# A change to a kernel

A Trainium2 kernel in Tile. Each change is traced through the code before it is run; then its result is given, and at the end why.

## The inputs

From the reference program:

~~~python
D_MODEL = 1024
BATCH = 1
SEQ = 256
DEPTH = 2
HEAD_DIM = 64
BLOCK = 128
RMS_EPS = 1e-6
SWA_Q_HEADS = 8
SWA_KV_HEADS = 2
SWA_WINDOW = 128
FOX_HEADS = 8
SSM_EXPAND = 2
SSM_D_INNER = SSM_EXPAND * D_MODEL
SSM_HEAD_DIM = 64
SSM_HEADS = SSM_D_INNER // SSM_HEAD_DIM
SSM_GROUPS = 4
SSM_STATE = 128
SSM_CONV = 4
SSM_CHUNK = 128
D_FF = 2816
N_ATTN_LAYERS = (DEPTH + 1) // 2
N_SSM_LAYERS = DEPTH // 2
SWA_Q_W = SWA_Q_HEADS * HEAD_DIM
SWA_KV_W = SWA_KV_HEADS * HEAD_DIM
FOX_W = FOX_HEADS * HEAD_DIM
ATTN_SPLITS = np.cumsum([SWA_Q_W, SWA_KV_W, SWA_KV_W, FOX_W, FOX_W, FOX_W]).tolist()
ATTN_IN_W = SWA_Q_W + 2 * SWA_KV_W + 3 * FOX_W + FOX_HEADS
ATTN_OUT_W = SWA_Q_W + FOX_W
SSM_BC_W = SSM_GROUPS * SSM_STATE
SSM_CONV_W = SSM_D_INNER + 2 * SSM_BC_W
SSM_IN_W = SSM_D_INNER + SSM_CONV_W + SSM_HEADS
kernel_name = "hybrid_swa_fox_mamba2_macaron"
_first_inputs = setup_inputs
_narrow_inputs = setup_inputs
~~~

The reference program's inputs, by name, type and shape:

~~~text
x: float32 [1, 256, 1024]
ffn1_norm: float32 [2, 1024]
ffn1_w_gate: float32 [2, 1024, 2816]
ffn1_w_up: float32 [2, 1024, 2816]
ffn1_w_down: float32 [2, 2816, 1024]
mix_norm: float32 [2, 1024]
ffn2_norm: float32 [2, 1024]
ffn2_w_gate: float32 [2, 1024, 2816]
ffn2_w_up: float32 [2, 1024, 2816]
ffn2_w_down: float32 [2, 2816, 1024]
attn_w_in: float32 [1, 1024, 2312]
attn_forget_bias: float32 [1, 8]
swa_q_norm: float32 [1, 64]
swa_k_norm: float32 [1, 64]
swa_sinks: float32 [1, 8]
fox_q_norm: float32 [1, 64]
fox_k_norm: float32 [1, 64]
attn_w_out: float32 [1, 1024, 1024]
ssm_w_in: float32 [1, 1024, 5152]
ssm_conv_w: float32 [1, 4, 3072]
ssm_conv_b: float32 [1, 3072]
ssm_dt_bias: float32 [1, 32]
ssm_a_log: float32 [1, 32]
ssm_d_skip: float32 [1, 32]
ssm_norm: float32 [1, 2048]
ssm_w_out: float32 [1, 2048, 1024]
~~~

## The kernel

This version passes the check below.

~~~python
from contextlib import ExitStack, nullcontext
import concourse.bass as bass
import concourse.tile as tile
from concourse import mybir
from concourse.masks import make_identity
from concourse._compat import with_exitstack
F32 = mybir.dt.float32
F32R = mybir.dt.float32r
AF = mybir.ActivationFunctionType
ALU = mybir.AluOpType
AX = mybir.AxisListType
P = 128
S = 256
D = 1024
KT = D // P
DFF = 2816
NFT = DFF // P
HD = 64
EPS = 1e-6
BIG = 1.0e30
NB = 8
RAW = 4
PF = 4
TAIL = 4
L_N0, L_N1, L_NX = 6.5, 3.0, 16.5
HIGH = 300
WARM = 6
CONV = 0
L_HEAD, L_FG, L_SM, L_PT = 7.0, 20.0, 5.0, 2.5
L_DT, L_GATE, L_S0, L_S1, L_S2, L_S3, L_SD, L_RT = 18.0, 7.0, 2.0, 6.0, 1.0, 2.0, 6.0, 2.0
WIN = 3
C_FL = 0
C_DT = C_FL + KT * 32
C_CW = C_DT + KT * 32
C_CB = C_CW + 24 * 4
C_QA = C_CB + 24
C_KA = C_QA + 1
C_QF = C_KA + 1
C_KF = C_QF + 1
C_FB = C_KF + 1
C_DB = C_FB + 1
C_AL = C_DB + 1
NSM = C_AL + 1
HK = NFT - 2
DOWN = [(c, k) for k0, k1 in ((0, HK), (HK, NFT)) for c in range(2) for k in range(k0, k1)]
START = [(b, k) for k in range(KT - 2) for b in range(4)]
START += [(b, k) for b in range(4) for k in range(KT - 2, KT)]
DOWN += [(c, k) for c in range(2, KT) for k in range(NFT)]
class Weights:
    def __init__(self, nc, raw, hl, src):
        self.nc, self.raw, self.hl, self.src = nc, raw, hl, src
        self.n = src.shape[0]
        self.loaded = self.split = self.next = self.freed = 0
        self.raws, self.parts = {}, {}
    def load(self, upto):
        while self.loaded < min(upto, self.n):
            t = self.raw.tile([P, 1024], F32, tag="raw", name="raw")
            if self.loaded:
                self.nc.sync.dma_start(t, self.src[self.loaded])
            self.raws[self.loaded] = t
            self.loaded += 1
    def convert(self):
        u = self.split
        self.load(u + RAW)
        w = self.raws.pop(u)
        hi = self.hl.tile([P, 1024], F32R, tag="hi", name="hi")
        lo = self.hl.tile([P, 1024], F32R, tag="lo", name="lo")
        self.split += 1
        self.parts[u] = (hi, lo)
        n = 1024 if u > 1 else 512 if u else 256
        for c in range(0, 1024, n):
            if c == 512:
                yield
            cs = slice(c, c + n)
            self.nc.scalar.copy(hi[:, cs], w[:, cs])
            self.nc.vector.tensor_tensor(lo[:, cs], w[:, cs], hi[:, cs].bitcast(F32), ALU.subtract)
        yield
    def ahead(self, upto):
        upto = min(upto, self.freed + NB, self.n)
        while self.split < upto:
            for _ in self.convert():
                pass
    def take(self):
        u = self.next
        self.next += 1
        self.ahead(u + 1 + PF)
        assert u < self.split
        return self.parts.pop(u)
    def free(self, n=1):
        self.freed += n
@with_exitstack
def tile_trunk(ctx, tc, x, wp, sm, gains, ssm_norm, sinks, dskip, out):
    nc = tc.nc
    V, A, G, T = nc.vector, nc.scalar, nc.gpsimd, nc.tensor
    cp = ctx.enter_context(tc.tile_pool(name="cp", bufs=1))
    raw = ctx.enter_context(tc.tile_pool(name="rawp", bufs=RAW))
    hl = ctx.enter_context(tc.tile_pool(name="hlp", bufs=NB))
    st = ctx.enter_context(tc.tile_pool(name="stp", bufs=4))
    ps = ctx.enter_context(tc.tile_pool(name="psp", bufs=4, space=bass.MemoryType.PSUM))
    pt = ctx.enter_context(tc.tile_pool(name="ptp", bufs=2, space=bass.MemoryType.PSUM))
    pb_ = ctx.enter_context(tc.tile_pool(name="pbp", bufs=2, space=bass.MemoryType.PSUM))
    dr = ctx.enter_context(tc.tile_pool(name="drp", bufs=1, space=bass.MemoryType.DRAM))
    def bank():
        return ps.tile([P, 512], F32, tag="mm", name="mm")
    def sbank():
        return pb_.tile([P, 512], F32, tag="sb", name="sb")
    def tbank():
        return pt.tile([P, 512], F32, tag="tp", name="tp")
    h = cp.tile([P, KT, S], F32, name="h")
    gn = cp.tile([P, 6 * KT], F32, name="gn")
    smt = cp.tile([P, NSM], F32, name="smt")
    W = Weights(nc, raw, hl, wp)
    nc.scalar.dma_start(gn, gains)
    W.load(1)
    for c0, c1 in ((0, 256), (256, 1024)):
        nc.sync.dma_start(W.raws[0][:, c0:c1], wp[0, :, c0:c1])
    for k0, k1 in ((0, 1), (1, 2), (2, 4), (4, 6), (6, 8)):
        nc.scalar.dma_start(h[:, k0:k1, :], x[:, k0:k1, :])
    W.load(RAW)
    idle = cp.tile([P, P], F32, name="idle")
    V.memset(idle, 0.0)
    warm = tbank()
    for _ in range(WARM):
        T.matmul(warm[:, 0:P], idle, idle, start=True, stop=True)
    ident = cp.tile([P, P], F32, name="ident")
    make_identity(nc, ident)
    mhalf = cp.tile([P, 8], F32, name="mhalf")
    V.memset(mhalf, -0.5)
    one2 = cp.tile([P, 2], F32, name="one2")
    V.memset(one2, 1.0)
    A.activation(one2, one2, AF.Copy)
    xhl = cp.tile([P, KT, 2, S], F32R, name="xhl")
    xh, xl = xhl[:, :, 0, :], xhl[:, :, 1, :]
    bg, due, deps = [], {}, {}
    now = [0.0]
    def step(g):
        try:
            due[g] = now[0] + (next(g) or 0.0)
        except StopIteration:
            if g in bg:
                bg.remove(g)
    def post(*gens, delay=0.0, after=()):
        for g in gens:
            due[g] = now[0] + delay
            deps[g] = after
            bg.append(g)
    def tick(dt):
        now[0] += dt
        ready = [g for g in bg if not any(d in bg for d in deps[g])]
        for g in ready[:WIN]:
            if due[g] <= now[0]:
                step(g)
    def need(*gens):
        for g in gens:
            if g in bg:
                need(*deps[g])
            while g in bg:
                step(g)
    def split_evac(dh, dl, src):
        i = A.copy(dh, src)
        V.tensor_tensor(dl, src, dh.bitcast(F32), ALU.subtract)
        return i
    def rstd_of(ssq, n, add=None):
        r = st.tile([P, n], F32, tag="rstd", name="rstd")
        if add is None:
            G.tensor_scalar(r, ssq, EPS, None, ALU.add)
        else:
            G.tensor_scalar(r, ssq, add, EPS, ALU.add, ALU.add)
        G.tensor_tensor(r, r, mhalf[:, 0:n], ALU.pow)
        return r
    sqa = cp.tile([P, S], F32, name="sqa")
    rn = {}
    def refresh(k, norm, sq=True):
        g = gn[:, norm * KT + k : norm * KT + k + 1]
        i = A.activation(xh[:, k, :], h[:, k, :], AF.Copy, scale=g)
        V.scalar_tensor_tensor(xl[:, k, :], h[:, k, :], g, xh[:, k, :].bitcast(F32),
                               ALU.mult, ALU.subtract)
        if sq:
            squares(k)
        return i
    def squares(k):
        q = cp.tile([P, S], F32, tag="sq", name="sqb", bufs=3) if k else sqa
        A.activation(q, h[:, k, :], AF.Square, scale=1.0 / 32.0)
        if k:
            G.tensor_tensor(sqa, sqa, q, ALU.add)
    def norm_job(high=HIGH):
        b = tbank()
        for t in range(2):
            for e in range(2):
                c = t * P + e * 64
                T.matmul(b[e * 64 : e * 64 + 64, 2 * t : 2 * t + 2], sqa[:, c : c + 64], one2,
                         start=True, stop=True)
        with tc.high_priority(offset=high) if high else nullcontext():
            r = st.tile([P, 2], F32, tag="rn", name="rn")
            V.tensor_scalar(r, b[:, 0:4:2], EPS, None, ALU.add)
            G.tensor_tensor(r, r, mhalf[:, 0:2], ALU.pow)
        yield L_N1
        b = tbank()
        for t in range(2):
            T.matmul(b[:, t * P : (t + 1) * P], r[:, t : t + 1].broadcast_to([P, P]), ident,
                     start=True, stop=True)
        with tc.high_priority(offset=high) if high else nullcontext():
            rB = cp.tile([P, S], F32, tag="rB", name="rB", bufs=2)
            A.copy(rB, b[:, 0:S])
        rn[0], rn[1] = r, rB
        yield
    def post_norm(delay=L_N0, high=HIGH):
        j = norm_job(high)
        post(j, delay=delay)
        return j
    def rb2():
        return rn[1][:, None, :].broadcast_to([P, 2, S])
    def pairs(acc):
        return acc.rearrange("p (k c) -> p k c", k=2)
    def mm_a(acc, sh, sl_, wh, wl, start, stop):
        T.matmul(acc, sh, wh, start=start, stop=False)
        T.matmul(acc, sh, wl, start=False, stop=False)
        T.matmul(acc, sl_, wh, start=False, stop=stop)
    def mm_b(acc, wh, wl, mh, ml, start, stop):
        T.matmul(acc, wh, mh, start=start, stop=False)
        T.matmul(acc, wh, ml, start=False, stop=False)
        T.matmul(acc, wl, mh, start=False, stop=stop)
    def chunk(nk=2, nu=4):
        accs = [bank(), bank()]
        n = 1024 // nk
        for j in range(nu):
            wh, wl = W.take()
            for t in range(2):
                ts_ = slice(t * P, (t + 1) * P)
                for i in range(nk):
                    k = j * nk + i
                    ws = slice(i * n, (i + 1) * n)
                    mm_a(accs[t][:, 0:n], xh[:, k, ts_], xl[:, k, ts_], wh[:, ws], wl[:, ws],
                         k == 0, k == KT - 1)
                tick(1.3)
            W.free()
        return accs
    def pair_t(first=False):
        acc = bank()
        us = [None, None]
        runs = [(0, 0, 6), (1, 0, 6), (0, 6, 8), (1, 6, 8)] if first else [(0, 0, 8), (1, 0, 8)]
        for q, k0, k1 in runs:
            if us[q] is None:
                us[q] = W.take()
            wh, wl = us[q]
            for k in range(k0, k1):
                ks = slice(k * P, (k + 1) * P)
                mm_b(acc[:, q * S : (q + 1) * S], wh[:, ks], wl[:, ks], xh[:, k, :], xl[:, k, :],
                     (q, k) == (0, 0), (q, k) == (1, KT - 1))
                if k % 2:
                    tick(0.65)
            if k1 == KT:
                W.free()
        return acc
    def proj_out(order, hi_of, lo_of, norm, before=None):
        accs = [bank() for _ in range(4)]
        n = len(order)
        def mm(u, i, b):
            k = order[i]
            for e in range(2):
                c = slice((2 * b + e) * P, (2 * b + e + 1) * P)
                mm_b(accs[b][:, e * S : (e + 1) * S], u[0][:, c], u[1][:, c], hi_of(k), lo_of(k),
                     i == 0 and e == 0, i == n - 1 and e == 1)
            tick(0.65)
        for i in range(n - TAIL):
            if before is not None:
                before(i)
            u = W.take()
            for b in range(4):
                mm(u, i, b)
            W.free()
        if before is not None:
            for i in range(n - TAIL, n):
                before(i)
        us = [W.take() for _ in range(TAIL)]
        for b in range(4):
            for q, i in enumerate(range(n - TAIL, n)):
                mm(us[q], i, b)
                if b == 3:
                    W.free()
            with tc.high_priority(offset=HIGH):
                hv = h[:, 2 * b : 2 * b + 2, :].rearrange("p k c -> p (k c)")
                V.tensor_tensor(hv, accs[b], hv, ALU.add)
                refresh(2 * b, norm)
                refresh(2 * b + 1, norm)
        return post_norm()
    def run(u, blocks):
        def cut(j):
            return slice(j * P, (j + 1) * P)
        for acc, j, m, first, _ in blocks:
            T.matmul(acc, u[0][:, cut(j)], m.rearrange("p e c -> p (e c)"), start=first, stop=False)
            tick(0.23)
        for acc, j, m, _, last in blocks:
            T.matmul(acc[:, 0:S], u[1][:, cut(j)], m[:, 0, :], start=False, stop=last)
            tick(0.12)
    def column(acc):
        run(W.take(), [(acc, k, xhl[:, k], k == 0, k == KT - 1) for k in range(KT)])
        W.free()
    def ffn(nj, norm, ready=3):
        with tc.tile_pool(name="ffp", bufs=1, reuse_waits="tile") as fp:
            ht = fp.tile([P, NFT, 2, S], F32R, name="ht")
            def total(acc, tag):
                b_ = fp.tile([P, S], F32, tag="lo" + tag, name="lo" + tag, bufs=2)
                A.copy(b_, acc[:, S : 2 * S])
                t_ = fp.tile([P, S], F32, tag="sum" + tag, name="sum" + tag, bufs=4)
                V.tensor_tensor(t_, acc[:, 0:S], b_, ALU.add)
                return t_
            def gate(s_):
                V.tensor_tensor(s_, s_, rn[1], ALU.mult)
                A.activation(s_, s_, AF.Silu)
                V.tensor_tensor(s_, s_, rn[1], ALU.mult)
            def up(f, t_, s_):
                V.tensor_tensor(t_, t_, s_, ALU.mult)
                split_evac(ht[:, f, 0, :], ht[:, f, 1, :], t_)
            accs = [sbank(), sbank(), bank(), bank()]
            for n in range(0, len(START), 4):
                if n % 8 == 0:
                    u = W.take()
                run(u, [(accs[b], (n + j) % 8, xhl[:, k], k == 0, k == KT - 1)
                        for j, (b, k) in enumerate(START[n : n + 4])])
                if n % 8 == 4:
                    W.free()
                for b, k in START[n : n + 4]:
                    if k == KT - 1:
                        accs[b] = total(accs[b], "gu"[b % 2])
            late = [(0, accs[0], accs[1]), (1, accs[2], accs[3])]
            def finish():
                q, a, b = late.pop(0)
                gate(a)
                up(q, b, a)
            for f in range(2, NFT):
                g_, u_ = bank(), bank()
                column(g_)
                if f == ready:
                    need(nj)
                if f >= ready and late:
                    finish()
                s_ = total(g_, "g")
                ahead = not late
                if ahead:
                    gate(s_)
                column(u_)
                t_ = total(u_, "u")
                if ahead:
                    up(f, t_, s_)
                else:
                    late.append((f, s_, t_))
                    if f >= ready:
                        finish()
                if f == 10 and norm == 1:
                    nc.sync.dma_start(smt, sm)
            accs, blocks = {}, []
            for n, (d, k) in enumerate(DOWN):
                if n % 8 == 0:
                    u = W.take()
                if k == 0:
                    accs[d] = bank()
                blocks.append((accs[d], n % 8, ht[:, k], k == 0, k == NFT - 1))
                if n % 8 == 7 or k == NFT - 1:
                    run(u, blocks)
                    blocks = []
                if n % 8 == 7:
                    W.free()
                if k == NFT - 1:
                    with tc.high_priority(offset=HIGH):
                        for e in range(2):
                            V.scalar_tensor_tensor(h[:, d, :], accs[d][:, e * S : (e + 1) * S], 0.5,
                                                   h[:, d, :], ALU.mult, ALU.add)
                        if norm is None:
                            nc.sync.dma_start(out[:, d, :], h[:, d, :])
                        else:
                            refresh(d, norm)
            return None if norm is None else post_norm()
    def split_small(pool, c0, n, tag, bufs):
        a = pool.tile([P, 2, n], F32R, tag=tag, name="wsm", bufs=bufs)
        A.copy(a[:, 0, :], smt[:, c0 : c0 + n])
        V.tensor_tensor(a[:, 1, :], smt[:, c0 : c0 + n], a[:, 0, :].bitcast(F32), ALU.subtract)
        return a[:, 0, :], a[:, 1, :]
    def small_proj(w2):
        acc = bank()
        o = acc[0:32, 0:S]
        wh, wl = w2
        for k in range(KT):
            ksl = slice(k * 32, (k + 1) * 32)
            T.matmul(o, wh[:, ksl], xh[:, k, :], start=(k == 0), stop=False)
            T.matmul(o, wh[:, ksl], xl[:, k, :], start=False, stop=False)
            T.matmul(o, wl[:, ksl], xh[:, k, :], start=False, stop=(k == KT - 1))
        return o
    def log1p_exp(q, xb):
        l, e, u = q
        A.activation(e, xb, AF.Abs)
        i = A.activation(e, e, AF.Exp, scale=-1.0)
        V.tensor_scalar(u, e, 1.0, None, ALU.add)
        A.activation(l, u, AF.Ln)
        V.scalar_tensor_tensor(e, u, 1.0, e, ALU.subtract, ALU.subtract)
        V.reciprocal(u, u)
        V.tensor_tensor(e, e, u, ALU.mult)
        V.tensor_tensor(l, l, e, ALU.subtract)
        return i
    def attention(nj, norm):
        with ExitStack() as es:
            ap = es.enter_context(tc.tile_pool(name="atp", bufs=1, reuse_waits="tile"))
            kfT = ap.tile([P, 4, S], F32, name="kfT")
            qfT = ap.tile([P, 4, S], F32, name="qfT")
            qaT = ap.tile([P, 4, S], F32, name="qaT")
            kaT = ap.tile([P, 2, S], F32, name="kaT")
            vf = ap.tile([P, 2, 512], F32, name="vf")
            va = ap.tile([P, 2, P], F32, name="va")
            oh = ap.tile([P, 8, S], F32R, name="oh")
            ol = ap.tile([P, 8, S], F32R, name="ol")
            fbc = ap.tile([P, 8, S], F32, name="fbc")
            nb0 = ap.tile([P, 8, P], F32, name="nb0")
            fq = ap.tile([P, 2, 32], F32, name="fq")
            snk = ap.tile([P, 8], F32, name="snk")
            msk = ap.tile([P, 2, P], F32, name="msk")
            wfl = split_small(ap, C_FL, KT * 32, "wfl", 1)
            nc.sync.dma_start(snk, sinks.partition_broadcast(P))
            V.memset(msk, 0.0)
            G.affine_select(out=msk[:, 0, :], in_=msk[:, 0, :], pattern=[[1, P]],
                            compare_op=ALU.is_ge, fill=BIG, base=-1, channel_multiplier=-1)
            G.affine_select(out=msk[:, 1, :], in_=msk[:, 1, :], pattern=[[-1, P]],
                            compare_op=ALU.is_ge, fill=BIG, base=0, channel_multiplier=1)
            def head_norm(acc, nh, dst, gcol, t, dup=1):
                w = nh * HD
                sq = ap.tile([P, 512], F32, tag="sq", name="sq", bufs=2)
                A.activation(sq[:, 0:w], acc[:, 0:w], AF.Square, scale=rs8[:, t : t + 1])
                ssq = st.tile([P, 8], F32, tag="hss", name="hss")
                V.tensor_reduce(ssq[:, 0:nh], sq[:, 0:w].rearrange("p (n d) -> p n d", n=nh),
                                AX.X, ALU.add)
                r = rstd_of(ssq[:, 0:nh], nh)
                G.tensor_scalar(r, r, rn[0][:, t : t + 1], None, ALU.mult)
                av = acc[:, 0:w].rearrange("p (n d) -> p n d", n=nh)
                hv = ap.tile([P, 512], F32, tag="hv", name="hv", bufs=2)
                for q in range(dup):
                    o_ = hv[:, 0 : w * dup].rearrange("p (n q d) -> p n q d", n=nh, q=dup)[:, :, q, :]
                    V.tensor_tensor(o_, av, r[:, :, None].broadcast_to([P, nh, HD]), ALU.mult)
                yield L_HEAD
                b = tbank()
                nt = w * dup // P
                for k in range(nt):
                    T.transpose(b[:, k * P : (k + 1) * P], hv[:, k * P : (k + 1) * P], ident)
                A.activation(dst[:, 0:nt, t * P : (t + 1) * P],
                             b[:, 0 : nt * P].rearrange("p (k c) -> p k c", k=nt),
                             AF.Copy, scale=smt[:, gcol : gcol + 1])
                yield
            def forget(acc):
                q = ap.tile([32, 4, S], F32, name="fq4")
                xb, l, lf, one = (q[:, i, :] for i in range(4))
                V.tensor_tensor(xb, acc, rn[1][0:32, :], ALU.mult)
                V.tensor_scalar(xb, xb, smt[0:32, C_FB : C_FB + 1], None, ALU.add)
                log1p_exp((l, lf, one), xb)
                V.scalar_tensor_tensor(lf, xb, 0.0, l, ALU.min, ALU.subtract)
                G.memset(one, 1.0)
                cum = xb
                V.tensor_tensor_scan(cum, one, lf, 0.0, ALU.mult, ALU.add)
                scr = dr.tile([8, S], F32, name="scr_f")
                nc.sync.dma_start(scr, cum[0:8, :])
                nc.sync.dma_start(fbc, scr[None, :, :].partition_broadcast(P))
                yield L_FG
                b = tbank()
                for t in range(2):
                    T.transpose(b[:, t * 32 : (t + 1) * 32], cum[:, t * P : (t + 1) * P],
                                ident[0:32, 0:32])
                V.tensor_copy(fq, b[:, 0:64].rearrange("p (t c) -> p t c", t=2))
                yield
                for dst, src in ((nb0, fbc[:, :, 0:P]), (fbc[:, :, P:S], fbc[:, :, P:S])):
                    G.affine_select(out=dst, in_=src, pattern=[[0, 8], [-1, P]],
                                    compare_op=ALU.is_ge, fill=BIG, base=0, channel_multiplier=1)
                yield
            def attend(fox, t, pairs):
                K = P * (t + 1)
                npr = len(pairs)
                qT = qfT if fox else qaT
                sc = [sbank(), sbank()]
                for q, j in enumerate(pairs):
                    for e in range(2):
                        rs = slice(e * HD, e * HD + HD)
                        kT_ = kfT[rs, j, 0:K] if fox else kaT[rs, j // 2, 0:K]
                        T.matmul(sc[e][:, q * K : (q + 1) * K], qT[rs, j, t * P : (t + 1) * P],
                                 kT_, start=True, stop=True)
                nh = 2 * npr
                pb = ap.tile([P, 2, 512], F32, tag="pb", name="pb", bufs=2)
                mx = st.tile([P, 2, 4], F32, tag="mx", name="mx")
                den = st.tile([P, 2, 4], F32, tag="den", name="den")
                for e in range(2):
                    sv = sc[e][:, 0 : npr * K].rearrange("p (n k) -> p n k", n=npr)
                    pv = pb[:, e, 0 : npr * K].rearrange("p (n k) -> p n k", n=npr)
                    if fox:
                        h0 = 2 * pairs[0] + e
                        nb = (fbc if t else nb0)[:, h0 : h0 + 2 * npr - 1 : 2, :]
                    else:
                        nb = msk.rearrange("p a b -> p (a b)")[:, None, S - K : S].broadcast_to([P, npr, K])
                    V.scalar_tensor_tensor(pv, sv, 0.125, nb, ALU.mult, ALU.subtract)
                for e in range(2):
                    pv = pb[:, e, 0 : npr * K].rearrange("p (n k) -> p n k", n=npr)
                    V.tensor_reduce(mx[:, e, 0:npr], pv, AX.X, ALU.max)
                if not fox:
                    h0 = 2 * pairs[0]
                    sk = snk[:, h0 : h0 + nh].rearrange("p (n e) -> p e n", e=2)
                    V.tensor_tensor(mx[:, :, 0:npr], mx[:, :, 0:npr], sk, ALU.max)
                nm = st.tile([P, 2, 4], F32, tag="nm", name="nm")
                if fox:
                    h0 = 2 * pairs[0]
                    fv = fq[:, t, h0 : h0 + nh].rearrange("p (n e) -> p e n", e=2)
                    V.tensor_tensor(mx[:, :, 0:npr], mx[:, :, 0:npr], fv, ALU.add)
                    V.tensor_tensor(nm[:, :, 0:npr], fv, mx[:, :, 0:npr], ALU.subtract)
                else:
                    V.tensor_scalar(nm[:, :, 0:npr], mx[:, :, 0:npr], -1.0, None, ALU.mult)
                for e in range(2):
                    for q in range(npr):
                        pq = pb[:, e, q * K : (q + 1) * K]
                        A.activation(pq, pq, AF.Exp, bias=nm[:, e, q : q + 1],
                                     accum_out=den[:, e, q : q + 1])
                if not fox:
                    es_ = st.tile([P, 2, 4], F32, tag="es", name="es")
                    V.tensor_tensor(es_[:, :, 0:npr], sk, mx[:, :, 0:npr], ALU.subtract)
                    A.activation(es_[:, :, 0:npr], es_[:, :, 0:npr], AF.Exp)
                    V.tensor_tensor(den[:, :, 0:npr], den[:, :, 0:npr], es_[:, :, 0:npr], ALU.add)
                rd = st.tile([P, 2, 4], F32, tag="rd", name="rd")
                V.reciprocal(rd[:, :, 0:npr], den[:, :, 0:npr])
                pv = pb[:, :, 0 : npr * K].rearrange("p e (n k) -> p e n k", n=npr)
                V.tensor_tensor(pv, pv, rd[:, :, 0:npr, None].broadcast_to([P, 2, npr, K]), ALU.mult)
                yield L_SM
                pT = ap.tile([P, 2, 512], F32, tag="pT", name="pT", bufs=2)
                for e in range(2):
                    b = tbank()
                    for k in range(npr * K // P):
                        T.transpose(b[:, k * P : (k + 1) * P], pb[:, e, k * P : (k + 1) * P], ident)
                    if e:
                        A.copy(pT[:, e, 0 : npr * K], b[:, 0 : npr * K])
                    else:
                        V.tensor_copy(pT[:, e, 0 : npr * K], b[:, 0 : npr * K])
                yield L_PT
                o = sbank()
                nk = K // P
                for q, j in enumerate(pairs):
                    for k in range(nk):
                        for e in range(2):
                            if fox:
                                c = (2 * j + e) * HD
                                v_ = vf[:, k, c : c + HD]
                            else:
                                v_ = va[:, k, (j // 2) * HD : (j // 2 + 1) * HD]
                            T.matmul(o[e * HD : (e + 1) * HD, q * P : (q + 1) * P], v_,
                                     pT[:, e, (q * nk + k) * P : (q * nk + k + 1) * P],
                                     start=(k == 0), stop=(k == nk - 1))
                kt0 = (4 if fox else 0) + pairs[0]
                split_evac(oh[:, kt0 : kt0 + npr, t * P : (t + 1) * P],
                           ol[:, kt0 : kt0 + npr, t * P : (t + 1) * P],
                           o[:, 0 : npr * P].rearrange("p (k c) -> p k c", k=npr))
                yield
            aqa = chunk()
            need(nj)
            rs8 = st.tile([P, 2], F32, tag="rs8", name="rs8")
            G.tensor_scalar(rs8, rn[0], 0.125, None, ALU.mult)
            qa_j = [head_norm(aqa[t], 8, qaT, C_QA, t) for t in range(2)]
            post(*qa_j)
            fg_j = forget(small_proj(wfl))
            post(fg_j)
            tick(2.6)
            aka = chunk(4, 2)
            for t in range(2):
                A.activation(va[:, t, :], aka[t][:, P : 2 * P], AF.Copy, scale=rn[0][:, t : t + 1])
            ka_j = [head_norm(aka[t], 2, kaT, C_KA, t, dup=2) for t in range(2)]
            post(*ka_j)
            swa = [attend(False, 0, [0, 1, 2, 3]), attend(False, 1, [0, 1]),
                   attend(False, 1, [2, 3])]
            akf = chunk()
            kf_j = [head_norm(akf[t], 8, kfT, C_KF, t) for t in range(2)]
            post(*kf_j)
            for j in kf_j:
                step(j)
            post(*swa, after=qa_j + ka_j)
            aqf = chunk()
            qf_j = [head_norm(aqf[t], 8, qfT, C_QF, t) for t in range(2)]
            post(*qf_j)
            for j in qf_j:
                step(j)
            avf = chunk()
            for t in range(2):
                A.activation(vf[:, t, :], avf[t], AF.Copy, scale=rn[0][:, t : t + 1])
            fd = qf_j + kf_j + [fg_j]
            fox = [attend(True, 0, [0, 1, 2, 3]), attend(True, 1, [0, 1]),
                   attend(True, 1, [2, 3])]
            need(*swa)
            post(*fox, after=fd)
            def before(i):
                if i >= 4:
                    need(*fox)
            return proj_out(list(range(8)), lambda k: oh[:, k, :], lambda k: ol[:, k, :],
                            norm, before)
    def ssm(nj, norm):
        with ExitStack() as es:
            sp = es.enter_context(tc.tile_pool(name="ssp", bufs=1, reuse_waits="tile"))
            CT = sp.tile([P, 4, S], F32, name="CT")
            BT = sp.tile([P, 4, S], F32, name="BT")
            yhl = {}
            db = sp.tile([P, 32], F32, name="db")
            dtn = sp.tile([P, 2, 32], F32, name="dtn")
            acn = sp.tile([P, 2, 32], F32, name="acn")
            nac = sp.tile([P, 2, 32], F32, name="nac")
            eac = sp.tile([P, 32], F32, name="eac")
            scr = dr.tile([32, S], F32, name="scr_a")
            wdt = split_small(sp, C_DT, KT * 32, "yb", 8)
            nc.sync.dma_start(db, dskip.partition_broadcast(P))
            def dts(acc):
                q = sp.tile([32, 4, S], F32, tag="yb", name="dq4", bufs=8)
                xb, l, ad, one = (q[:, i, :] for i in range(4))
                V.tensor_tensor(xb, acc, rn[1][0:32, :], ALU.mult)
                V.tensor_scalar(xb, xb, smt[0:32, C_DB : C_DB + 1], None, ALU.add)
                first = log1p_exp((l, ad, one), xb)
                V.scalar_tensor_tensor(xb, xb, 0.0, l, ALU.max, ALU.add)
                dT, ac = xb, l
                ea = sp.tile([32, 1], F32, name="ea")
                with tc.issue_after(first.ins):
                    A.activation(ea, smt[0:32, C_AL : C_AL + 1], AF.Exp)
                V.tensor_scalar(ad, dT, ea, -1.0, ALU.mult, ALU.mult)
                G.memset(one, 1.0)
                for c in range(2):
                    cs = slice(c * P, (c + 1) * P)
                    V.tensor_tensor_scan(ac[:, cs], one[:, cs], ad[:, cs], 0.0, ALU.mult, ALU.add)
                nc.sync.dma_start(scr, ac)
                yield L_DT
                b = tbank()
                i32 = ident[0:32, 0:32]
                for t in range(2):
                    T.transpose(b[:, t * 32 : (t + 1) * 32], dT[:, t * P : (t + 1) * P], i32)
                    T.transpose(b[:, 64 + t * 32 : 96 + t * 32], ac[:, t * P : (t + 1) * P], i32)
                V.tensor_copy(dtn, b[:, 0:64].rearrange("p (t c) -> p t c", t=2))
                V.tensor_copy(acn, b[:, 64:128].rearrange("p (t c) -> p t c", t=2))
                V.tensor_scalar(nac, acn, -1.0, None, ALU.mult)
                yield
            def conv2(acc, cts, dsts):
                xr = sp.tile([P, 512], F32, tag="cvx", name="cvx", bufs=2)
                V.tensor_tensor(pairs(xr), pairs(acc), rb2(), ALU.mult)
                for q in range(2):
                    ct, dst = cts[q], dsts[q]
                    a_ = xr[:, q * S : (q + 1) * S]
                    o_ = sp.tile([P, S], F32, tag="cv", name="cv", bufs=2)
                    cw = smt[:, C_CW + ct * 4 : C_CW + ct * 4 + 4]
                    A.activation(o_, a_, AF.Identity, scale=cw[:, 3:4],
                                 bias=smt[:, C_CB + ct : C_CB + ct + 1])
                    for d_ in range(1, 4):
                        V.scalar_tensor_tensor(o_[:, d_:S], a_[:, 0 : S - d_], cw[:, 3 - d_ : 4 - d_],
                                               o_[:, d_:S], ALU.mult, ALU.add)
                    A.activation(dst, o_, AF.Silu)
            y1, ngs = {}, {}
            sgs, skip, squared = {}, {}, {}
            def seg(g):
                sg = sgs[g] = sp.tile([P, 2, 8, P], F32, tag="seg", name="seg", bufs=2)
                for c in range(2):
                    nc.sync.dma_start(sg[:, c], scr[None, g * 8 : g * 8 + 8, c * P : (c + 1) * P]
                                      .partition_broadcast(P))
                return sg
            def ssd(g, xT):
                hs = slice(g * 8, g * 8 + 8)
                sg = seg(g) if g == 0 else sgs[g]
                for c in range(2):
                    with tc.issue_after(skip[g - 1].ins) if g else nullcontext():
                        G.affine_select(out=sg[:, c], in_=sg[:, c], pattern=[[0, 8], [1, P]],
                                        compare_op=ALU.is_ge, fill=-BIG, base=0, channel_multiplier=-1)
                b = tbank()
                for c in range(2):
                    cs = slice(c * P, (c + 1) * P)
                    T.matmul(b[:, cs], BT[:, g, cs], CT[:, g, cs], start=True, stop=True)
                T.transpose(b[:, 256:384], BT[:, g, 0:P], ident)
                cb = sp.tile([P, 2, P], F32, tag="cb", name="cb", bufs=1)
                A.copy(cb, b[:, 0:S].rearrange("p (c l) -> p c l", c=2))
                bn = sp.tile([P, P], F32, tag="bn", name="bn", bufs=1)
                A.copy(bn, b[:, 256:384])
                yield L_S0
                if g < 3:
                    seg(g + 1)
                yt = sp.tile([P, 2, 8, HD], F32, tag="yb", name="y1", bufs=8)
                xd = []
                for c in range(2):
                    b = tbank()
                    for k in range(4):
                        T.transpose(b[:, k * P : (k + 1) * P], xT[:, k, c * P : (c + 1) * P], ident)
                    bv = b.rearrange("p (n d) -> p n d", n=8)
                    A.copy(yt[:, c], bv)
                    xd_ = sp.tile([P, 8, HD], F32, tag="xd", name="xd", bufs=2)
                    V.tensor_tensor(xd_, bv, dtn[:, c, hs, None].broadcast_to([P, 8, HD]), ALU.mult)
                    skip[g] = G.tensor_tensor(yt[:, c], yt[:, c], db[:, hs, None].broadcast_to([P, 8, HD]),
                                              ALU.mult)
                    xd.append(xd_)
                    yield
                i = squared.get((g - 1, 1)) or squared.get((g - 1, 0))
                for c in (1, 0):
                    for q in range(8):
                        with tc.issue_after(i.ins) if i is not None else nullcontext():
                            i = A.activation(sg[:, c, q, :], sg[:, c, q, :], AF.Exp,
                                             bias=nac[:, c, g * 8 + q : g * 8 + q + 1])
                if g == 0:
                    with tc.issue_after(i.ins):
                        A.activation(eac, acn[:, 1, :], AF.Exp)
                xe = sp.tile([P, 8, HD], F32, tag="xe", name="xe", bufs=2)
                V.tensor_tensor(xe, xd[0], sg[:, 0, :, P - 1 : P].broadcast_to([P, 8, HD]), ALU.mult)
                for c in range(2):
                    V.tensor_tensor(sg[:, c], sg[:, c], cb[:, c : c + 1, :].broadcast_to([P, 8, P]), ALU.mult)
                    yield L_S1 + L_S2 * c
                bs = sbank()
                T.matmul(bs, bn, xe.rearrange("p n d -> p (n d)"), start=True, stop=True)
                sta = sp.tile([P, 512], F32, tag="sta", name="sta", bufs=1)
                A.copy(sta, bs)
                yield L_S3
                for c in range(2):
                    b = sbank()
                    for q in range(8):
                        for e in range(2):
                            es_ = slice(e * 64, e * 64 + 64)
                            T.matmul(b[es_, q * HD : (q + 1) * HD], sg[:, c, q, es_], xd[c][:, q, :],
                                     start=True, stop=True)
                    V.tensor_tensor(yt[:, c], yt[:, c], b.rearrange("p (n d) -> p n d", n=8), ALU.add)
                    yield
                b = sbank()
                T.matmul(b, CT[:, g, P:S], sta, start=True, stop=True)
                tmp = sp.tile([P, 8, HD], F32, tag="xe", name="tmp", bufs=2)
                V.tensor_tensor(tmp, b.rearrange("p (n d) -> p n d", n=8),
                                eac[:, hs, None].broadcast_to([P, 8, HD]), ALU.mult)
                V.tensor_tensor(yt[:, 1], yt[:, 1], tmp, ALU.add)
                y1[g] = yt
                yield
            def gate(g, t, sz):
                if t == 0:
                    yhl[g] = (sp.tile([P, 4, S], F32R, tag="yb", name="yh", bufs=8),
                              sp.tile([P, 4, S], F32R, tag="yb", name="yl", bufs=8))
                    ngs[g] = sp.tile([P, 512], F32, tag="ng", name="ng", bufs=1)
                    nc.sync.dma_start(ngs[g], ssm_norm[:, g * 512 : (g + 1) * 512].partition_broadcast(P))
                yh, yl = yhl[g]
                y = y1[g][:, t].rearrange("p n d -> p (n d)")
                V.tensor_tensor(y, y, sz, ALU.mult)
                ssq = st.tile([P, 1], F32, tag="gss", name="gss")
                squared[g, t] = A.activation(sz, y, AF.Square, scale=512.0 ** -0.5, accum_out=ssq)
                r = rstd_of(ssq, 1)
                yield L_RT
                V.scalar_tensor_tensor(sz, y, r, ngs[g], ALU.mult, ALU.mult)
                yield L_GATE - L_RT
                b = tbank()
                for k in range(4):
                    T.transpose(b[:, k * P : (k + 1) * P], sz[:, k * P : (k + 1) * P], ident)
                ts_ = slice(t * P, (t + 1) * P)
                split_evac(yh[:, :, ts_], yl[:, :, ts_],
                           b.rearrange("p (k c) -> p k c", k=4))
                yield
            def silu_z(accs):
                r = []
                for t in range(2):
                    s_ = sp.tile([P, 512], F32, tag="sz", name="sz", bufs=4)
                    A.activation(s_, accs[t], AF.Silu, scale=rn[0][:, t : t + 1])
                    r.append(s_)
                return r
            jobs, gates = [], []
            def pair(cts, dsts):
                conv2(pair_t(), cts, dsts)
            for g in range(4):
                if g > 1:
                    need(jobs[g - 2])
                xT = sp.tile([P, 4, S], F32, tag="xsT", name="xsT", bufs=2)
                bc = (16 + g, 20 + g), (BT[:, g, :], CT[:, g, :])
                if g == 0:
                    a0 = pair_t(True)
                    aj = small_proj(wdt)
                    tick(2.6)
                    a1 = pair_t()
                    need(nj)
                    conv2(a0, *bc)
                    jd = dts(aj)
                    post(jd)
                    conv2(a1, (0, 1), (xT[:, 0, :], xT[:, 1, :]))
                else:
                    pair(*bc)
                for q in range(2 if g == 0 else 0, 4, 2):
                    pair((g * 4 + q, g * 4 + q + 1), (xT[:, q, :], xT[:, q + 1, :]))
                jobs.append(ssd(g, xT))
                post(jobs[g], delay=L_SD, after=[jd] + jobs[:g])
                az = chunk()
                if g > 1:
                    need(*gates[g - 2])
                sz = silu_z(az)
                gates.append([gate(g, t, sz[t]) for t in range(2)])
                post(*gates[g], after=[jobs[g]])
            def before(i):
                if i % 4 == 0:
                    need(*gates[i // 4])
            return proj_out(list(range(16)), lambda k: yhl[k // 4][0][:, k % 4, :],
                            lambda k: yhl[k // 4][1][:, k % 4, :], norm, before)
    for k in range(KT):
        last = refresh(k, 0, False)
        if k % 2 == 0:
            first = W.convert()
        next(first, None)
    W.ahead(RAW + 1)
    with tc.issue_after(last.ins):
        for k in range(KT):
            squares(k)
    nj = post_norm(L_NX, 0)
    nj = ffn(nj, 1, 4)
    nj = attention(nj, 2)
    nj = ffn(nj, 3)
    nj = ffn(nj, 4)
    nj = ssm(nj, 5)
    ffn(nj, None)
    assert W.next == W.n, (W.next, W.n)
def _pack(i):
    import numpy as np
    units = []
    def cols(w, c0, n):
        a = w[:, c0 : c0 + n].reshape(KT, P, n).transpose(1, 0, 2).reshape(P, KT * n)
        for j in range(KT * n // 1024):
            units.append(a[:, j * 1024 : (j + 1) * 1024])
    def rows(w, order):
        for k in order:
            units.append(w[k * P : (k + 1) * P, :])
    def ffn(nm, l):
        g, u, d = i[nm + "_w_gate"][l], i[nm + "_w_up"][l], i[nm + "_w_down"][l]
        a = np.stack([(g, u)[b % 2][k * P : (k + 1) * P, b // 2 * P : (b // 2 + 1) * P] for b, k in START], 1)
        for j in range(0, len(START), 8):
            units.append(a[:, j : j + 8].reshape(P, 1024))
        for f in range(2, NFT):
            for w in (g, u):
                cols(w, f * P, P)
        a = np.stack([d[k * P : (k + 1) * P, c * P : (c + 1) * P] for c, k in DOWN], 1)
        for j in range(0, len(DOWN), 8):
            units.append(a[:, j : j + 8].reshape(P, 1024))
    ffn("ffn1", 0)
    w = i["attn_w_in"][0]
    cols(w, 0, 512)
    cols(w, 512, 256)
    cols(w, 1280, 512)
    cols(w, 768, 512)
    cols(w, 1792, 512)
    rows(i["attn_w_out"][0], range(8))
    ffn("ffn2", 0)
    ffn("ffn1", 1)
    w = i["ssm_w_in"][0]
    for g in range(4):
        for c in (4096 + g * P, 4608 + g * P):
            cols(w, c, P)
        for c in range(4):
            cols(w, 2048 + g * 512 + c * P, P)
        cols(w, g * 512, 512)
    rows(i["ssm_w_out"][0], range(16))
    ffn("ffn2", 1)
    wp = np.ascontiguousarray(np.stack(units))
    sm = np.zeros((P, NSM), np.float32)
    def padded(w, n, c):
        a = np.zeros((KT, P, 32), np.float32)
        a[:, :, 0:n] = w.reshape(KT, P, n)
        sm[:, c : c + KT * 32] = a.transpose(1, 0, 2).reshape(P, KT * 32)
    padded(i["attn_w_in"][0][:, 2304:2312], 8, C_FL)
    padded(i["ssm_w_in"][0][:, 5120:5152], 32, C_DT)
    sm[:, C_CW : C_CW + 96] = i["ssm_conv_w"][0].T.reshape(24, P, 4).transpose(1, 0, 2).reshape(P, 96)
    sm[:, C_CB : C_CB + 24] = i["ssm_conv_b"][0].reshape(24, P).T
    for nm, c in (("swa_q_norm", C_QA), ("swa_k_norm", C_KA), ("fox_q_norm", C_QF), ("fox_k_norm", C_KF)):
        sm[:, c] = np.concatenate([i[nm][0], i[nm][0]])
    sm[0:8, C_FB] = i["attn_forget_bias"][0]
    sm[0:32, C_DB] = i["ssm_dt_bias"][0]
    sm[0:32, C_AL] = i["ssm_a_log"][0]
    gains = np.stack([i["ffn1_norm"][0], i["mix_norm"][0], i["ffn2_norm"][0],
                      i["ffn1_norm"][1], i["mix_norm"][1], i["ffn2_norm"][1]])
    return {
        "x": np.ascontiguousarray(i["x"][0].T.reshape(KT, P, S).transpose(1, 0, 2)),
        "wp": wp,
        "sm": sm,
        "gains": np.ascontiguousarray(gains.reshape(6, KT, P).transpose(2, 0, 1).reshape(P, 6 * KT)),
        "ssm_norm": np.ascontiguousarray(i["ssm_norm"]),
        "sinks": np.ascontiguousarray(i["swa_sinks"]),
        "dskip": np.ascontiguousarray(i["ssm_d_skip"]),
    }
def kernel(**inputs):
    import numpy as _np
    import concourse.bacc as _bacc
    import concourse.tile as _tile
    from concourse import mybir as _mybir
    from concourse.bass_utils import run_bass_kernel_spmd as _run
    packed = _pack({k: _np.asarray(v) for k, v in inputs.items()})
    nc = _bacc.Bacc("TRN2", target_bir_lowering=False, num_devices=1)
    arrays, args = {}, []
    for name, a in packed.items():
        arrays[f"in_{name}_dram"] = a
        args.append(nc.dram_tensor(f"in_{name}_dram", a.shape, _mybir.dt.from_np(a.dtype), kind="ExternalInput").ap())
    args.append(nc.dram_tensor("out_0_dram", (P, KT, S), _mybir.dt.float32, kind="ExternalOutput").ap())
    with _tile.TileContext(nc) as tc:
        tile_trunk(tc, *args)
    r = _run(nc, [arrays], core_ids=[0])
    o = r.results[0]["out_0_dram"]
    return _np.ascontiguousarray(o.transpose(2, 1, 0)).reshape(1, S, D)
~~~

## The check

Each version is built for the chip and then run in the instruction-level simulator with its race detector on. The run must end, and the outputs must be finite and agree with the reference within bounds. A version can fail by a data race, a semaphore race, a deadlock, NaN or inf, wrong values, a read of memory that it has not written, or a refusal by the build. The simulator fills memory that was never written with NaN and refuses most reads of bytes that still belong to an earlier tile. Tile gives a tile its slot at its first write; tiles of one tag take their slots in the order in which the code first writes them, while other ready work may be reordered; a deadlock over slots is found when the kernel is built.

## Change 1, to the kernel above

~~~diff
--- before.py
+++ after.py
@@ -685,7 +685,7 @@
                                               ALU.mult)
                     xd.append(xd_)
                     yield
-                i = squared.get((g - 1, 1)) or squared.get((g - 1, 0))
+                i = None
                 for c in (1, 0):
                     for q in range(8):
                         with tc.issue_after(i.ins) if i is not None else nullcontext():
@@ -713,7 +713,7 @@
                                      start=True, stop=True)
                     V.tensor_tensor(yt[:, c], yt[:, c], b.rearrange("p (n d) -> p n d", n=8), ALU.add)
                     yield
-                b = sbank()
+                b = bank()
                 T.matmul(b, CT[:, g, P:S], sta, start=True, stop=True)
                 tmp = sp.tile([P, 8, HD], F32, tag="xe", name="tmp", bufs=2)
                 V.tensor_tensor(tmp, b.rearrange("p (n d) -> p n d", n=8),
~~~

### Trace

1. The diff, hunk by hunk.
 - Hunk 1 sets `i = None` where `i` was the previous group's `squared[...]` Square. The first of the sixteen Exp activations loses its `issue_after` edge; the other fifteen stay chained. Buffers touched: `sg`, `nac`.
 - Hunk 2 takes the final `b` of `ssd` from `bank()` (pool `psp`, tag `mm`, 4 slots) instead of `sbank()` (pool `pbp`, tag `sb`, 2 slots). Shape stays [128, 512] F32, one 2 KiB bank.

2. Hunk 1: does the edge carry data? The Exp reads and writes `sg[:, c, q, :]` with bias `nac`. The Square reads `y` of group g-1 and writes `sz` and `ssq`. The tiles are disjoint, so the edge only shaped ACT order. `sg` is written by the DMA in `seg` and by `affine_select`, both tracked as tile accesses. For `g == 0`, `i` was already None, and `i.ins` in `A.activation(eac, ...)` uses the last Exp, which is bound by then. Nothing is lost here except an order of convenience.

3. Hunk 2, legality: the matmul writes 512 fp32 columns, one bank, with `start=True, stop=True`. VectorE reads `b` as its only PSUM input, and `eac` is in SBUF. Both are legal; the Trainium skill's PSUM page limits a matmul to one bank and VectorE to one PSUM tensor input.

4. Hunk 2, slots while groups 0 to 2 run. Who else holds `mm` tiles? `pair_t` holds 1, `chunk` holds 2, and the opening of g=0 holds `a0`, `aj`, `a1`, which is 3, before any `ssd` job is posted. A job finishing in a `pair_t` or `chunk` asks for one more, at most 3 of 4 together. Each of those accumulators ends without waiting on that job's output, so a slot comes free. No trouble in this stretch.

5. Slots in `proj_out`: `accs = [bank() for _ in range(4)]`. At i=0, `mm(u, 0, b)` for b=0..3 writes all four, taking every `mm` slot. They are released only after `V.tensor_tensor(hv, accs[b], hv, ALU.add)`, following the matmul with i=15. Question: does any `ssd` job still have its last segment to trace then?

6. Timing of `jobs[3]`. It is posted with `delay=L_SD` = 6 after the last `pair` of g=3. Its yields total at least L_S0 2 + L_S1 6 + (L_S1+L_S2) 7 + L_S3 2 = 17, so the `bank()` segment cannot be reached by `tick` before 23 units. Between post and `proj_out` lies only `az = chunk()`, 4 units by 2 ticks of 1.3 = 10.4. `need(*gates[1])` forces only gates[1] and, through `deps`, jobs[1]. So at least 12.6 units remain when `proj_out` starts.

7. Inside `proj_out` each tick is 0.65, so 12.6 units is about 20 ticks, at four per i: i is 4 or more. The other way in is `before(12)`, `need(*gates[3])`, which pulls jobs[3]; that is later still. On either path the job's `T.matmul(b, CT[:, 3, P:S], sta, ...)` is the fifth first write on tag `mm` after all four `accs` were written at i=0. First writes of one tag keep code order, so the scheduler cannot move it ahead of them.

8. Does an acc free itself without `b`? accs[0] needs i=12..15, whose operands are `yhl[3][0][:, k % 4, :]`. Those come from `gate(3, t)` through `split_evac`. For t=1 the gate reads `y1[3][:, 1]`, which is written by `V.tensor_tensor(yt[:, 1], yt[:, 1], tmp, ALU.add)`, and `tmp` reads `b`. The cycle is: `b` waits for a slot of `accs`; `accs` waits for its last matmuls; those wait for `yh` and `yl` of group 3; those wait for `b`. The old `sbank()` pool is not used by `proj_out`, so the cycle was open there.

9. Weighing: hunk 1 is harmless. Hunk 2 closes a slot cycle that depends on trace order alone, not on timing in the machine, because the generator's clock fixes when the segment is traced. No data race or wrong value can come earlier, as the build itself cannot place the fifth `mm` tile. The forecast is a deadlock over PSUM slots, found while the kernel is built.

Verdict before the run: it deadlocks (chance of passing: 3 in 100).

### Result

The version deadlocked.

~~~text
DeadlockException: Deadlock detected!
Tile mm_9065 (needed by I-9066, InstMatmult from kernel.py::717) is waiting for a slot of tag 'mm' (without tag= or offset=, a tile's tag is its name) of pool 'psp' (bufs=4); all of that tag's slots are held by mm_8714, mm_8715, mm_8716, mm_8717.
Tile hi_9383 (needed by I-9385, InstTensorCopy from kernel.py::75) is waiting for a slot of tag 'hi' (without tag= or offset=, a tile's tag is its name) of pool 'hlp' (bufs=8); all of that tag's slots are held by hi_9055, hi_9106, hi_9138, hi_9168, hi_9212, hi_9218, hi_9224, hi_9230.
Tile raw_9403 (needed by I-9404, InstDMACopy from kernel.py::59) is waiting for a slot of tag 'raw' (without tag= or offset=, a tile's tag is its name) of pool 'rawp' (bufs=4); all of that tag's slots are held by raw_9216, raw_9222, raw_9228, raw_9381.
If the tiles on a line above must be live at the same time, raise bufs= for their tag or give some of them another tag.
  line 884, in kernel: with _tile.TileContext(nc) as tc:
~~~

## Why change 1 failed

Another version passed the same check. Against the failing version:

~~~diff
--- before.py
+++ after.py
@@ -685,7 +685,7 @@
                                               ALU.mult)
                     xd.append(xd_)
                     yield
-                i = None
+                i = squared.get((g - 1, 1)) or squared.get((g - 1, 0))
                 for c in (1, 0):
                     for q in range(8):
                         with tc.issue_after(i.ins) if i is not None else nullcontext():
@@ -713,7 +713,7 @@
                                      start=True, stop=True)
                     V.tensor_tensor(yt[:, c], yt[:, c], b.rearrange("p (n d) -> p n d", n=8), ALU.add)
                     yield
-                b = bank()
+                b = bank() if g < 3 else sbank()
                 T.matmul(b, CT[:, g, P:S], sta, start=True, stop=True)
                 tmp = sp.tile([P, 8, HD], F32, tag="xe", name="tmp", bufs=2)
                 V.tensor_tensor(tmp, b.rearrange("p (n d) -> p n d", n=8),
~~~

The message reports a slot cycle on tag `mm` of pool `psp`, which has `bufs=4`. In `proj_out`, `accs = [bank() for _ in range(4)]` is first written at i=0, so all four slots go to these tiles, likely mm_8714 to mm_8717. Each is freed only after `V.tensor_tensor(hv, accs[b], hv, ALU.add)`, which follows the matmuls of i=12 to 15. Those read `yhl[3]`, written by `gate(3, t)`. The t=1 gate reads `y1[3]`, whose second half needs `tmp`, and `tmp` reads the `b` that change 1 took from `bank()`. That tile, mm_9065, is a fifth first write, traced after the four, and it waits for a slot that only its own result can free. The rule is in the stated check (one tag's tiles are first written in code order), and the message confirms it. The waits of hi_9383 and raw_9403 are likely back-pressure from the stalled weight stream.

In the passing kernel `b = sbank()` used pool `pbp`, which `proj_out` never touches. The repair's `b = bank() if g < 3 else sbank()` restores that for group 3, the only group whose last `ssd` segment is traced inside `proj_out`, so the cycle is removed and not hidden.

On a chip. The build stops while the instructions are being ordered, so no program exists and nothing reaches a chip.

The trace in hindsight. The forecast was right, and by the right cause. Steps 5 to 8 decided it: four `mm` tiles held through i=15, `jobs[3]` unable to reach its last segment before 23 units, and `accs` depending on that segment through `yhl[3]`. The recount agrees: 6 + 2 + 6 + 7 + 2 = 23; the chunk ticks 4 × 2 × 1.3 = 10.4; at least 12.6 units remain, which is 20 ticks of 0.65, so the segment comes at i=4 at the earliest. The result settles that `mm` is the tag and that the matmul into `b` is the waiter. Step 4, on groups 0 to 2, is borne out by the repaired version, which keeps `bank()` there and passes. Step 2, on `i = None`, stays untested alone: the repair restores that line too.

To carry over. When a temporary moves to another PSUM pool, find where its job is traced, and check whether the tiles already holding every slot of that tag can be released without the temporary's own result.
